# A change to a kernel

A Trainium2 kernel in raw Bass. Each change is traced through the code before it is run; then its result is given, and at the end why.

## The inputs

From the reference program:

~~~python
D_MODEL = 1024
BATCH = 1
SEQ = 256
DEPTH = 2
N_MIXERS = 2
SSM_EXPAND = 2
SSM_D_INNER = SSM_EXPAND * D_MODEL
SSM_HEADDIM = 64
SSM_N_HEADS = SSM_D_INNER // SSM_HEADDIM
SSM_N_GROUPS = 8
SSM_HEADS_PER_GROUP = SSM_N_HEADS // SSM_N_GROUPS
SSM_D_STATE = 128
SSM_CONV_K = 4
SSM_CHUNK = 128
SSM_CONV_DIM = SSM_D_INNER + 2 * SSM_N_GROUPS * SSM_D_STATE
SSM_IN_DIM = SSM_D_INNER + SSM_CONV_DIM + SSM_N_HEADS
ATTN_HEAD_DIM = 64
ATTN_N_HEADS = D_MODEL // (2 * ATTN_HEAD_DIM)
ATTN_V_DIM = 2 * ATTN_HEAD_DIM
ATTN_QKV_DIM = 3 * D_MODEL
ROT_DIM = ATTN_HEAD_DIM // 4
ROPE_THETA = 500000.0
Q_BLOCK = 128
MOE_GROUPS = 4
MOE_EXPERTS_PER_GROUP = 8
MOE_N_EXPERTS = MOE_GROUPS * MOE_EXPERTS_PER_GROUP
MOE_TOP_K = 2
MOE_D_FF = 512
MOE_BLOCK = 128
DEEPNORM_ALPHA = (2 * DEPTH) ** 0.25
DEEPNORM_BETA = (8 * DEPTH) ** -0.25
NORM_EPS = 1e-5
N_SSM_LAYERS = (DEPTH + N_MIXERS - 1) // N_MIXERS
N_ATTN_LAYERS = DEPTH // N_MIXERS
N_META = 16
EXPAND = 2
BLOCK = 128
def setup_inputs(seed=0):
    out = dict(first_inputs(seed))
    for name, value in second_inputs(seed + 1).items():
        if name != "x":
            out[name + "_2"] = value
    return out
def setup_inputs(seed=0):
    import zlib
    import numpy as np
    out = dict(_drawn_inputs(seed))
    spreads = {}
    factors = {'ssm_d': 5.437,
     'ssm_norm_w': 3.256,
     'attn_lam_k2': 3.53,
     'attn_subln_w': 5.825,
     'norm_g_2': 6.636,
     'mla_g_q_lat_2': 8.0,
     'mla_g_kv_lat_2': 8.0,
     'mla_g_qn_2': 8.0,
     'mla_g_kn_2': 8.0,
     'swa_g_qn_2': 8.0,
     'swa_g_kn_2': 8.0,
     'swa_sink_2': 8.0,
     'lru_b_a_2': 64.0,
     'lru_b_x_2': 63.924,
     'lru_conv_b_2': 8.0}
    for name, (base, spread) in spreads.items():
        noise = np.random.default_rng([zlib.crc32(name.encode()), seed]).standard_normal(out[name].shape)
        drawn = base * np.exp(spread * noise) if base else spread * noise
        out[name] = jnp.asarray(drawn.astype(out[name].dtype))
    for name, factor in factors.items():
        out[name] = (out[name] * factor).astype(out[name].dtype)
    return out
~~~

## The kernel

This version passes the check below. Parts that the changes do not touch are left out, as marked.

~~~python
import itertools
import math
from contextlib import ExitStack
import numpy as np
import concourse.bass as bass
from concourse import mybir
ALU = mybir.AluOpType
ACT = mybir.ActivationFunctionType
AXX = mybir.AxisListType.X
F32 = mybir.dt.float32
BF16 = mybir.dt.bfloat16
I32 = mybir.dt.int32
# ... lines 13 to 16 left out
NE = 32
# ... lines 18 to 22 left out
LI = 0.8 - 0.6 * math.exp(-0.3)
COLS = {}
# ... lines 25 to 31 stand in the diff
ROWS = {}
_n = 0
# ... lines 34 to 38 left out
class Sig:
    def __init__(self, sem, keys, after=None):
        self.sem, self.keys, self.raised, self.after = sem, list(keys), 0, after
# ... lines 42 to 46 left out
    def up(self, *key):
        assert self.keys[self.raised] == key, (self.keys[self.raised], key)
        assert not self.after or self.after.raised == len(self.after.keys)
        self.raised += 1
        return self.sem, 1
# ... lines 52 to 56 left out
    def up(self):
        self.n += 1
        return self.sem, 1
# ... lines 60 to 65 left out
        before, self.gone[id(b)], self.at[key] = self.gone.get(id(b)), gone, b
# ... lines 67 to 76 left out
def each(*ranges):
    return list(itertools.product(*ranges))
def bc(ap, axis, n):
    a = ap.unsqueeze(axis)
    s = list(a.shape)
    s[axis] = n
    return a.broadcast_to(s)
# ... lines 84 to 102 left out
def build(nc, A, out):
    ctx = ExitStack()
    with ctx:
# ... lines 106 to 109 left out
        def sig(name, *ranges):
            return Sig(sem(name), each(*ranges))
        def then(before, *ranges):
            return Sig(before.sem, each(*ranges), before)
        ps = [ctx.enter_context(nc.psum_tensor(f"ps{i}", [128, 512], F32)) for i in range(8)]
        ring_t = sb("ring", [128, NSLOT, 4096])
        acum_rows = nc.dram_tensor("acum_rows", (32, 256), F32, kind="Internal").ap()
        cF = sb("cF", [128, 3, 128])
        ident, triu, triS = cF[:, 0, :], cF[:, 1, :], cF[:, 2, :]
# ... lines 119 to 121 left out
        ones = sb("ones", [128, 128])
# ... lines 123 to 126 left out
        posi = sb("posi", [128, 2], I32)
        wrt = sb("wrt", [128, 2, 8, 36])
# ... lines 129 to 135 stand in the diff
        work = sb("work", [128, 7680])
        small = sb("small", [128, 704])
        def C(name, i=0, n=1):
            b = COLS[name][0]
            return col[:, b + i:b + i + n]
# ... lines 141 to 143 left out
        def hrows(t):
            return h[:, t, :] if t < 2 else hm
# ... lines 146 to 152 left out
                i = e.matmul(bout, lhs(k), rhs(k), start=start and k == ks[0], stop=stop and k == ks[-1])
            return i
# ... lines 155 to 161 stand in the diff
        turned = Sig(sem("turned"), [(s, t, n) for s in ("x0", "m0", "f0", "m1") for t in range(2) for n in range(2)])
        xT_in = Sig(sem("xT_in"), [k for k in turned.keys if k[0] != "x0" or k[2] == 0])
        ln_var, ln_rs = Sig(sem("ln_var"), NORMS), Sig(sem("ln_rs"), NORMS)
        ln_out = Sig(sem("ln_out"), [k + (i,) for k in NORMS for i in range(2)])
        lg_mm = sig("lg_mm", range(2), range(2))
# ... lines 167 to 171 left out
        mm_conv, conv = sig("mm_conv", G8, range(2)), sig("conv", G8, range(2))
        mm_z, zs_in, cs_in = sig("mm_z", G8), sig("zs_in", G8), sig("cs_in", G8)
        tr_x, mm_cb, xd_in, Bl_in = sig("tr_x", G8), sig("mm_cb", G8), sig("xd_in", G8), sig("Bl_in", G8)
        mm_seg, acT_in, dec_d = sig("mm_seg", range(2)), sig("acT_in", range(1)), sig("dec_d", G8, range(2))
        rows_out, rows_in = sem("rows_out"), [sem("rows_in0"), sem("rows_in1")]
        x_in, first_in = [sem("x_in"), rows_out], [sem("first_in"), small_in]
        dec_e, dec_in = sig("dec_e", G8, range(2)), sig("dec_in", G8)
# ... lines 179 to 181 left out
        y_norm, tr_y, ygT_in = sig("y_norm", G8), sig("tr_y", G8), sig("ygT_in", G8)
        out_mm = sig("out_mm", (0, 8), range(2), range(2))
        L2, P16 = range(2), range(NE // 2)
        rank_mm, cnt_mm, ranked, flagged = (sig(n, L2) for n in ("rank_mm", "cnt_mm", "ranked", "flagged"))
        listed, weighted = sig("listed", L2, (0, 1) + tuple(range(2, NE // 2, 2))), sig("weighted", L2, P16)
        hb1_in, rest_in, hb2_in, hb3_in = (sig(n, L2) for n in ("hb1_in", "rest_in", "hb2_in", "hb3_in"))
        swt_mm, swt_in = sig("swt_mm", L2, P16), sig("swt_in", L2, P16)
        gat_mm, xg0, xg1 = sig("gat_mm", L2, P16, range(2)), sig("xg0", L2, P16), sig("xg1", L2, P16)
        silu_in, hs_in = sig("silu_in", L2, P16), sig("hs_in", L2, P16)
        gate_mm, up_mm = sig("gate_mm", L2, P16, range(2)), sig("up_mm", L2, P16, range(2))
# ... lines 192 to 197 stand in the diff
        lp_in, lam_mm, lam_e = (sig(n, range(1)) for n in ("lp_in", "lam_mm", "lam_e"))
        QKV = [(0, w, t) for t in range(2) for w in range(3)] + [(1, 2, 0)] + [
# ... lines 200 to 205 left out
        qkT_in = Sig(sem("qkT_in"), qkT_mm.keys)
# ... lines 207 to 210 left out
        ao_mm = sig("ao_mm", range(2), range(2), range(2))
        spl_abs, spl_ln = then(dt_abs, range(1)), then(dt_ln, range(1))
        ZR = [(0, 2), (0, 0), (0, 1), (1, 2), (1, 0), (1, 1)]
        z_sq, z_var, z_rs = Sig(y_sq.sem, ZR, y_sq), Sig(y_var.sem, ZR, y_var), Sig(sem("z_rs"), ZR)
        mz_in, mzT_in = then(ygT_in, range(1)), then(cs_in, range(1))
        mx_in = then(mzT_in, range(1))
        z_in = Sig(y_norm.sem, ZR[1:], y_norm)
        z_mm = Sig(tr_y.sem, [k + (n,) for k in ZR for n in range(2 if k[0] or k[1] < 2 else 1)], tr_y)
        zT_in = Sig(gated.sem, [k + (n,) for k in ZR[1:] for n in range(2)], gated)
        lat_mm = Sig(out_mm.sem, each((2, 0, 1), range(2)), out_mm)
# ... lines 221 to 230 left out
        pk_in = Sig(sem("pk_in"), [k for k in pq_in.keys if k[0] < 5])
# ... lines 232 to 242 left out
        ev_mm, ev_in, mv_in = sig("ev_mm", U8, range(2)), sig("ev_in", U8, range(2)), then(acT_in, range(1, 4))
        EO = [(0, 0, t, i) for t in range(2) for i in range(2)] + [(0, 8, 0, 0), (0, 8, 1, 0), (0, 0, 2, 0)] + [
            (0, 8, 0, 1), (0, 8, 1, 1), (0, 8, 2, 0)] + [
            (1, k, t, 0) for k in (0, 8) for t in ((2, 0, 1) if k else range(3))]
        eo_mm = Sig(sem("eo_mm"), EO)
# ... lines 248 to 254 stand in the diff
        class Ring:
            def __init__(self):
# ... lines 257 to 274 left out
            def before(self, *key):
                return self.chunks[key][2]
        ring = Ring()
# ... lines 278 to 338 left out
        segr, acT = lnb, zs[0:32, 0, 0, :]
        xde, Bl, S0 = m(256), m(128), m(256)
        m = Arena(small, 704)
        st, mv, rs_ = m(2, 2, 6), m(2, 2), m(2)
        m(2)
        gl, el, mk, wg, rk, oh, tmp = m(2, 8), m(2, 32), m(2, 32), m(2, 32), m(2, 32), m(2, 32), m(2, 32)
# ... lines 345 to 350 stand in the diff
        xgT, sg, hs, hT = m(2, 8, 256), m(512), m(512), m(4, 128)
        rest = xgT[:, 1].rearrange("p k n -> p (k n)").rearrange("p (t n) -> p t n", t=2)
# ... lines 353 to 357 left out
        pf, lp, lam = m(2), m(2), m(4)
# ... lines 359 to 404 left out
        oacc = [[ps[2], ps[3]], [ps[7], ps[5]]]
        ab, eb, ob = Banks(ps), Banks(ps), Banks(ps)
        def tensor_warm(e, bank, n):
            for i in range(n):
                e.matmul(bank[:, :], identb, negU.rearrange("p a b -> p (a b)"), start=True, stop=True)
# ... lines 410 to 439 left out
        def tensor_scan(e, g, part):
# ... lines 441 to 457 left out
            elif part == 1:
# ... lines 459 to 467 left out
                e.wait_ge(*xd_in(g))
# ... lines 469 to 472 left out
            elif part == 2:
                e.wait_ge(*dec_in(g))
# ... lines 475 to 490 left out
        def tensor_out(e, k0, t, n):
# ... lines 492 to 495 left out
            if k0 == 0 and t == 1:
                e.wait_ge(*(zs_in(7) if n == 0 else dec_d(7, 1)))
# ... lines 498 to 500 left out
            project(e, oacc[t][n][:, :], lambda k: ygT[:, k, t * 128:(t + 1) * 128], lambda k: wv[:, k - k0, :],
                    range(k0, k0 + 8), start=k0 == 0, stop=k0 == 8).then_inc(*out_mm.up(k0, t, n))
        def tensor_router(e, l, bank, turn, idle):
            s = f"m{l}"
# ... lines 505 to 538 stand in the diff
                e.wait_ge(*hb1_in(l))
                e.wait_ge(*hb2_in(l))
# ... lines 541 to 546 stand in the diff
                    e.wait_ge(*(ys1 if i else ys0)(l, 0 if s < 4 else s - 3))
                for k in range(4 if s < 2 else 2):
# ... lines 549 to 559 left out
        def tensor_turn_w(e, l, p):
            e.wait_ge(*weighted(l, p))
            if p:
                e.wait_ge(*silu_in(l, p - 1))
            for t in range(2):
                last = e.transpose(swt_b(p)[:, t * 128:(t + 1) * 128], SW[:, p % 2, t, :], ident)
            last.then_inc(*swt_mm.up(l, p))
        def tensor_hidden(e, l, p):
# ... lines 568 to 572 left out
            for name, b, done in (("mg", gate_b, gate_mm), ("mu", up_b, up_mm)):
# ... lines 574 to 577 left out
                for a in range(2):
# ... lines 579 to 582 left out
                    for k in range(4):
                        for j in range(2):
# ... lines 585 to 590 stand in the diff
            e.wait_ge(*hs_in(l, p))
            for f in range(4):
                last = e.transpose(th_b[:, f * 128:(f + 1) * 128], hs[:, f * 128:(f + 1) * 128], ident)
# ... lines 594 to 608 left out
        def tensor_spread(e, l, p):
            e.wait_ge(*swt_in(l, p))
            for x, y in each(range(2), range(2)):
# ... lines 612 to 616 left out
                    last.then_inc(*last_mm.up(l, n, t))
            if p < NE // 2 - 1:
# ... lines 619 to 625 stand in the diff
                    tensor_spread(e, l, p - 1)
                if p == 1:
# ... lines 628 to 636 left out
            crowded(e, l, tensor_crowded, x_pe, X_PE, x_go_pe, v)
            tensor_spread(e, l, NE // 2 - 1)
        X_PE = [(t, what) for t in range(2) for what in ("u", "T", "d0", "d1")]
        X_DVE = [(t, what) for t in range(2) for what in ("x", "h", "hT")] + [(2, "shift"), (2, "back")]
# ... lines 641 to 669 stand in the diff
                last.then_inc(*xp.up(t, "u"))
                e.wait_ge(*xd(t, "h"))
                for f in range(4):
                    last = e.transpose(ps[2][:, f * 128:(f + 1) * 128], hx[:, f * 128:(f + 1) * 128], ident)
# ... lines 674 to 685 left out
        def vector_crowded(e, l, i, x):
# ... lines 687 to 695 left out
            e.tensor_copy(wtmp[:, :, 0:31], wres[:, :, 1:32]).then_inc(*xd.up(2, "shift"))
            e.wait_ge(*xd(2, "shift"))
            e.tensor_copy(wres[:, :, 0:31], wtmp[:, :, 0:31]).then_inc(*xd.up(2, "back"))
        def sync_crowded(e, l, i, x):
# ... lines 700 to 707 stand in the diff
            if ks[0] == 0:
                b, gone = ab.take(("qkv", hg, w, t), qkv_in(hg, w, t))
# ... lines 710 to 712 left out
            last = project(e, ab["qkv", hg, w, t][:, :], lambda k: xT[:, k, t * 128:(t + 1) * 128],
# ... lines 714 to 1161 left out
        def tensor_odd_first(e, name, c0, c1):
            e.wait_ge(*ring("ow", 0))
            wv = kview(8, 512)(ring.view("ow", 0))
            done, gone_in, skip = (oc_mm, oc_in, 0) if name == "oc" else (og_mm, og_in, 16)
# ... lines 1166 to 1288 left out
            tensor_router(e, 1, banks[0:2], banks[2:4], ab["acc", 0, 0])
            rank_b.append(ab["acc", 0, 1])
            count_b.append(banks[3])
            tensor_ranks(e, 1, rank_b[1], count_b[1], ab["acc", 0, 0])
# ... lines 1293 to 1299 left out
        def scalar_load_ln(e, i):
            e.dma_start(lnb[:, :, :], A["lnp"][i:i + 1, :, :].broadcast_to([128, 2, 1024])).then_inc(ln_in, 16)
# ... lines 1302 to 1314 left out
        def scalar_mamba(e):
# ... lines 1316 to 1320 left out
            e.activation(t1, t1, ACT.Exp, scale=-1.0).then_inc(*as_.up())
            e.wait_ge(*as_())
            e.activation(t2, t1, ACT.Ln, bias=1.0).then_inc(*dt_ln.up(0))
            e.wait_ge(*acT_in(0))
            e.dma_start(acum_rows, acT).then_inc(rows_out, 16)
            e.wait_ge(*dte_d(0))
            e.activation(dte, dte, ACT.Exp).then_inc(*as_.up())
            e.activation(expa, acum, ACT.Exp).then_inc(*expa_e.up(0))
            scalar_cs(e, 0)
            e.wait_ge(rows_out, 32)
# ... lines 1331 to 1333 left out
            for g in range(8):
# ... lines 1335 to 1337 left out
                e.copy(Bl, ps[1][:, 0:128]).then_inc(*Bl_in.up(g))
                for t in range(2):
                    e.wait_ge(*dec_d(g, t))
# ... lines 1341 to 1346 left out
                e.copy(S0, ps[6][:, 0:256]).then_inc(*S0_in.up(g))
                e.wait_ge(*gated(g))
                e.activation(xD[:, 0], yv[:, 0], ACT.Square, accum_out=ssq[:, 0:1]).then_inc(*as_.up())
# ... lines 1350 to 1354 left out
                e.activation(ygT[:, 2 * g, :], ps[4][:, 0:256], ACT.Copy, scale=C("norm_w", 2 * g)).then_inc(*as_.up())
                e.activation(ygT[:, 2 * g + 1, :], ps[4][:, 256:512], ACT.Copy,
                             scale=C("norm_w", 2 * g + 1)).then_inc(*ygT_in.up(g))
            e.wait_ge(late, 64)
            e.wait_ge(*mm_off(6))
            e.activation(cs[0:16, 0].rearrange("p a b -> p (a b)"), hm[0:16], ACT.Square, scale=1.0 / 32,
                         accum_out=mst[0:16, 0:1]).then_inc(*z_sq.up(0, 2))
            e.wait_ge(*z_rs(0, 2))
            e.activation(hm[0:16], hm[0:16], ACT.Copy, scale=mst[0:16, 0:1]).then_inc(*mz_in.up(0))
        def scalar_mixed(e, l, turn):
# ... lines 1365 to 1384 stand in the diff
            k = 4 * (s % 2) + 2 * i
            return xgT[:, s // 2 % 2, k:k + 2, :]
        def scalar_gathered(e, l, s):
            e.wait_ge(*gat_mm(l, s, 1))
            e.copy(gathered(s, 1), row_b[1][:, :].rearrange("p (k n) -> p k n", k=4 if s < 2 else 2)
                   ).then_inc(*xg1.up(l, s))
        def scalar_turned_w(e, l, p):
            e.wait_ge(*swt_mm(l, p))
            if p > 1:
# ... lines 1394 to 1399 stand in the diff
            e.wait_ge(*rest_in(l))
            e.copy(hb[:, 1], rest).then_inc(*hb2_in.up(l))
            for p in P16:
# ... lines 1403 to 1411 left out
                e.copy(hT, th_b[:, :].rearrange("p (f s) -> p f s", f=4)).then_inc(*hT_in.up(l, p))
# ... lines 1413 to 1422 left out
                e.copy(ys[:, 512:1024], row_b[1][:, :]).then_inc(*ys1.up(l, p))
            crowded(e, l, scalar_crowded, x_act, X_ACT, x_go_act, v)
        def scalar_qkv(e, hg, w, t):
            e.wait_ge(*qkv_mm(hg, w, t))
            e.copy((qs, ks_, vs_[hg])[w][:, t, :], ab["qkv", hg, w, t][:, :]).then_inc(*qkv_in.up(hg, w, t))
        def scalar_turned_qk(e, hg, w):
            for hp in range(2):
                e.wait_ge(*qkT_mm(hg, w, hp))
                e.copy((qT, kT)[w][hg][:, 2 * hp:2 * hp + 2, :],
                       ab["qkT", hg, w, hp][:, :].rearrange("p (j t) -> p j t", j=2)).then_inc(*qkT_in.up(hg, w, hp))
        HALF = (slice(0, 128), slice(128, 384))
        def scalar_scores(e, hd):
            i = hd % 2
            e.wait_ge(*sc_max(hd))
            for c in range(2):
                b = ab["sc", hd, c]
                e.activation(ae[i][:, c, 0:128], b[:, 0:128], ACT.Exp, bias=mxs[i][:, c, 0:1], scale=64 ** -0.5,
                             accum_out=sums[i][:, c, 0:1]).then_inc(*as_.up())
                e.activation(ae[i][:, c, 128:384], b[:, 128:384], ACT.Exp, bias=mxs[i][:, c, 1:2], scale=64 ** -0.5,
                             accum_out=sums[i][:, c, 1:2]).then_inc(*sc_exp.up(hd, c))
        def scalar_turned_p(e, hd):
            e.wait_ge(*pT_mm(hd))
            e.copy(aT[hd % 2], ab["pT", hd][:, 0:384].rearrange("p (a b) -> p a b", a=3)).then_inc(*pT_in.up(hd))
        def scalar_values(e, hd):
            b = ab["av", hd]
            e.wait_ge(*av_mm(hd))
            e.copy(osb[:, hd % 4], b[:, 0:256].rearrange("p (t e) -> p t e", t=2)).then_inc(*as_.up())
# ... lines 1450 to 1558 left out
        def scalar_even_scores(e, u, j):
            e.wait_ge(*es_max(u, j))
            for t in range(3):
                r, b = (mrows(j), eb["es", u, 0, 2]) if t == 2 else (slice(0, 128), eb["es", u, j, t])
                e.activation(es[j][r, t, :], b[r, 0:272], ACT.Exp, bias=mxn[j][r, t:t + 1],
                             scale=128 ** -0.5 if u >= 4 else 192 ** -0.5,
# ... lines 1565 to 1658 left out
        def scalar_odd(e):
            scalar_odd_gate(e, 0)
            for cb in range(8):
# ... lines 1662 to 1671 left out
                for dst, scale, done in ((tt[i], spl, lt_in), (aa[i], sp3, la_in)):
                    for j, r in each(range(2), range(2)):
                        at = 16 * r + 2 * cb + j
                        a = e.activation(dst[:, j, r, 16 * r:272], rr[i][:, j, r, 16 * r:272], ACT.Tanh if done is lt_in else ACT.Exp,
                                         scale=scale[:, at:at + 1])
# ... lines 1677 to 1711 left out
        def vector_mamba(e):
# ... lines 1713 to 1739 left out
            for g in range(8):
# ... lines 1741 to 1769 left out
                for t in range(2):
                    e.wait_ge(*dec_e(g, t))
                    e.tensor_tensor(dec[:, t], dec[:, t], bc(ps[1][:, 128 + 128 * t:256 + 128 * t], 1, 4),
                                    ALU.mult).then_inc(*(vs.up() if t == 0 else dec_in.up(g)))
# ... lines 1774 to 1778 left out
                e.wait_ge(*xd_in(g))
                e.tensor_tensor(yv, ps[0][:, :].rearrange("p (t n) -> p t n", t=2), xD, ALU.add).then_inc(*yv_in.up(g))
                e.wait_ge(*mm_off(g))
                e.tensor_tensor(xde.rearrange("p (h q) -> p h q", h=4),
                                ps[6][:, 0:256].rearrange("p (h q) -> p h q", h=4),
                                bc(expa[:, 1, hs_], 2, 64), ALU.mult).then_inc(*off_in.up(g))
# ... lines 1785 to 1796 left out
        def vector_residual(e, t, n, acc, done):
            hh = h[:, t, n * 512:(n + 1) * 512]
            e.wait_ge(*done(t, n))
            e.scalar_tensor_tensor(out=hh, in0=hh, scalar=ALPHA, in1=acc[n][:, :], op0=ALU.mult,
                                   op1=ALU.add).then_inc(*vs.up())
        def vector_stats(e, t, n):
            e.wait_ge(*vs())
            e.bn_stats(st[:, t, n, :], h[:, t, n * 512:(n + 1) * 512]).then_inc(*vs.up())
        def vector_ln(e, s, t, acc, done):
            for n in range(2):
                vector_residual(e, t, n, acc, done)
                vector_stats(e, t, n)
            vector_ln_var(e, s, t)
            vector_ln_rest(e, s, t)
        def vector_ln_var(e, s, t):
            e.wait_ge(*vs())
            e.bn_aggr(mv[:, t, :], st[:, t, :, :].rearrange("p a b -> p (a b)")).then_inc(*vs.up())
            e.wait_ge(*vs())
            e.tensor_scalar(rs_[:, t:t + 1], mv[:, t, 1:2], EPS1, None, ALU.add).then_inc(*ln_var.up(s, t))
        def vector_ln_gain(e, s, t):
            e.wait_ge(ln_in, 16 * (1 + ("m0", "f0", "m1", "f1").index(s)))
# ... lines 1818 to 1832 stand in the diff
            e.max_index(mi[:, t, :].bitcast(U32), mx[:, t, :], x).then_inc(*vs.up())
            e.wait_ge(*vs())
            e.tensor_copy(fi[:, t, :], mi[:, t, :].bitcast(U32)).then_inc(*vs.up())
            e.wait_ge(*vs())
        def vector_route(e, l, bank):
            iota = R("iota")
            e.memset(gl, LOW).then_inc(*vs.up())
            for t in range(2):
# ... lines 1841 to 1847 stand in the diff
                                ALU.subtract).then_inc(*vs.up())
# ... lines 1849 to 1856 stand in the diff
                e.wait_ge(*vs())
                e.scalar_tensor_tensor(out=mk[:, t, :], in0=iota[:, 0:32], scalar=fe[:, t, 1:2], in1=mk[:, t, :],
# ... lines 1859 to 1864 stand in the diff
            e.tensor_reduce(s4[:, :, 1], gl[:, :, 0:4], AXX, ALU.add).then_inc(*vs.up())
            e.tensor_tensor(oh, iota32, bc(fe[:, :, 1], 2, 32), ALU.is_equal).then_inc(*vs.up())
# ... lines 1867 to 1870 left out
            e.tensor_tensor(tmp, mk, oh, ALU.subtract).then_inc(*vs.up())
# ... lines 1872 to 1875 left out
            e.tensor_tensor(wg, tmp, bc(s4[:, :, 6], 2, 32), ALU.mult).then_inc(*vs.up())
            e.wait_ge(*vs())
            e.tensor_tensor(oh, oh, bc(s4[:, :, 7], 2, 32), ALU.mult).then_inc(*vs.up())
            e.wait_ge(*vs())
            e.tensor_tensor(wg, wg, oh, ALU.add).then_inc(*routed.up(l))
# ... lines 1881 to 1898 left out
        def vector_gathered(e, l, s):
            e.wait_ge(*gat_mm(l, s, 0))
            e.tensor_copy(gathered(s, 0), row_b[0][:, :].rearrange("p (k n) -> p k n", k=4 if s < 2 else 2)
                          ).then_inc(*xg0.up(l, s))
        def vector_moe(e, l):
# ... lines 1904 to 1908 left out
            e.wait_ge(*vs())
# ... lines 1910 to 1918 stand in the diff
            e.wait_ge(*cnt_mm(l))
            e.tensor_reduce(flag, count_b[l][:, 0:32], AXX, ALU.max).then_inc(*vs.up())
# ... lines 1921 to 1925 left out
            e.tensor_tensor(rest, h[:, 0:2, :], hb[:, 0], ALU.subtract).then_inc(*rest_in.up(l))
# ... lines 1927 to 1929 left out
            e.tensor_tensor(hb[:, 2], rest, hb[:, 1], ALU.subtract).then_inc(*hb3_in.up(l))
# ... lines 1931 to 1957 left out
        def vector_wrap(e, i):
# ... lines 1959 to 1962 left out
            e.tensor_scalar(a2, a2, MG, None, ALU.subtract).then_inc(*vs.up())
# ... lines 1964 to 2013 left out
            e.tensor_tensor(lp[:, 0:1], C("lamv", 0), C("lamv", 1), ALU.mult).then_inc(*vs.up())
            e.tensor_tensor(lp[:, 1:2], C("lamv", 2), C("lamv", 3), ALU.mult).then_inc(*lp_in.up(0))
# ... lines 2016 to 2091 left out
        def vector_norm(e, i, u):
            T = 2 if 0 < u < 4 else 3
# ... lines 2094 to 2107 left out
            c_, s_ = bc(ct[:, 0:T], 2, 2), bc(st_[:, 0:T], 2, 2)
# ... lines 2109 to 2125 left out
        def vector_even_scores(e, u, j):
            wide = u >= 4
            scale = 128 ** -0.5 if wide else 192 ** -0.5
# ... lines 2129 to 2173 left out
        def vector_even(e):
            def done(t, n):
# ... lines 2176 to 2250 left out
        def vector_odd_conv(e, cb):
# ... lines 2252 to 2254 left out
            for j in range(2):
# ... lines 2256 to 2259 left out
                for tap, (d0, d1, s0, s1) in ((0, (2, 272, 0, 270)), (1, (1, 272, 0, 271)), (3, (0, 271, 1, 272))):
# ... lines 2261 to 2263 left out
                    a.then_inc(*(oc_in.up(cb, j) if tap == 3 else vs.up()))
        def vector_odd_square(e, cb):
            i = cb % 2
            e.wait_ge(*lt_in(cb))
            if cb:
                e.wait_ge(*sq_in(cb - 1))
# ... lines 2270 to 2272 left out
            e.scalar_tensor_tensor(out=flat(tt[i]), in0=flat(tu), scalar=1.0, in1=flat(tt[i]), op0=ALU.add,
                                   op1=ALU.mult).then_inc(*sq_in.up(cb))
        def vector_odd_scan(e, cb):
# ... lines 2276 to 2278 left out
            e.tensor_tensor(flat(tt[i]), flat(tt[i]), flat(ii[i]), ALU.mult).then_inc(*b_in.up(cb))
            e.wait_ge(*b_in(cb))
            e.wait_ge(*la_in(cb))
            if cb:
                e.wait_ge(*y_in(cb - 1))
# ... lines 2284 to 2294 left out
            e.tensor_tensor(yT[:, 2 * cb:2 * cb + 2, real], hf[:, :, 0, real], sgt[i][:, :, real],
                            ALU.mult).then_inc(*y_in.up(cb))
# ... lines 2297 to 2311 left out
                    e.wait_ge(*oo_mm(8, n, t))
                    e.tensor_tensor(hh, hh, eb["oo", t, n][:, :], ALU.add).then_inc(*oo_in.up(n, t))
# ... lines 2314 to 2330 stand in the diff
            vector_odd(e)
        def pool_rsqrt(e, x, before, done):
# ... lines 2333 to 2335 left out
            e.wait_ge(*before)
            e.tensor_tensor(x, x, n[0:x.shape[0]], ALU.pow).then_inc(*done)
        def gpsimd(e):
# ... lines 2339 to 2352 left out
            e.memset(hm, 0.0).then_inc(*hm_zero.up(0))
# ... lines 2354 to 2362 left out
            for u in range(5):
                T = 2 if 0 < u < 4 else 3
                if u:
                    pool_rsqrt(e, s2[0][:, 0:T], nr_var(0, u), nr_rs.up(0, u))
                if u < 4:
                    e.wait_ge(*kp_in(0))
                    e.wait_ge(*pk_mm(u, T - 1))
                    e.tensor_copy(UK[:, 0:T, :, 128:192], bc(kp[:, 0:T], 2, 2)).then_inc(*kp_u.up(u))
# ... lines 2371 to 2377 left out
            for cb in range(8):
                e.wait_ge(*lr_in(cb, 7))
                e.wait_ge(*oc_in(cb, 1))
                e.tensor_tensor(ii[cb % 2], ii[cb % 2], bc(xc[cb % 2], 2, 2), ALU.mult).then_inc(*ix_in.up(cb))
        def sync_load(e, w, *key):
            if ring.before(*key):
                e.wait_ge(*ring.before(*key))
            e.dma_start(ring.view(*key)[:, 0:w.shape[-1]], w).then_inc(ring(*key)[0], 16)
        def sync_moe(e, l):
# ... lines 2387 to 2394 stand in the diff
            e.wait_ge(*dn_mm(l, NE // 2 - 1, 1))
            crowded(e, l, sync_crowded, None, None, x_go_sp, e.value_load(flag(l)))
        def sync(e):
# ... lines 2398 to 2409 left out
            for g in range(1, 8):
                sync_load(e, A["w_xz"][g - 1], "w", g)
                if g == 1:
                    e.dma_start(hm[0:16], A["meta"]).then_inc(late, 16)
                    e.dma_start(posi[:, :], A["pos"]).then_inc(late, 16)
                    e.dma_start(wrt[:, :, :, :].rearrange("p l k n -> p (l k n)"), A["wr"]).then_inc(late, 16)
# ... lines 2416 to 2472 left out
def host_layout(I):
# ... lines 2474 to 2496 left out
    def put(name, a):
        b, w = COLS[name]
        a = np.asarray(a).reshape(w, -1).T
        col[:a.shape[0], b:b + w] = a
    put("conv_w", I["ssm_conv_w"][0].reshape(4, 32, 128).transpose(1, 0, 2))
    put("conv_b", I["ssm_conv_b"][0])
    put("norm_w", I["ssm_norm_w"][0])
    put("subln", I["attn_subln_w"][0])
    put("ng0", I["norm_g_2"][0])
    put("ng1", I["norm_g_2"][1])
    put("gq", I["mla_g_q_lat_2"][0])
    put("gkv", I["mla_g_kv_lat_2"][0])
    put("lconv_w", I["lru_conv_w_2"][0].reshape(4, 16, 128).transpose(1, 0, 2))
    put("lconv_b", I["lru_conv_b_2"][0])
# ... lines 2511 to 2516 stand in the diff
    inv = np.power(f(500000.0), -np.arange(0, 16, 2, dtype=f) / f(16)).astype(f)
    for name, a in (("dt_bias", I["ssm_dt_bias"]), ("a_log", I["ssm_a_log"]), ("ssm_d", I["ssm_d"]),
                    ("mgq", I["mla_g_qn_2"]), ("mgk", I["mla_g_kn_2"]), ("sgq", I["swa_g_qn_2"]),
                    ("sgk", I["swa_g_kn_2"]), ("sink", I["swa_sink_2"]), ("inv", inv),
# ... lines 2521 to 2524 left out
    D["pos"] = c(I["positions"].reshape(2, 128).T.astype(np.int32))
# ... lines 2526 to 2571 left out
def kernel(**inputs):
# ... lines 2573 to 2575 left out
    I = {k: np.asarray(v) for k, v in inputs.items()}
# ... lines 2577 to 2587 left out
~~~

## The check

Each version is built for the chip and then run in the instruction-level simulator with its race detector on. The run must end, and the outputs must be finite and agree with the reference within bounds. A version can fail by a data race, a semaphore race, a deadlock, NaN or inf, wrong values, a read of memory that it has not written, or a refusal by the build. The simulator fills memory that was never written with NaN and refuses most reads of bytes that still belong to an earlier tile.

## Change 1, to the kernel above

~~~diff
--- before.py
+++ after.py
@@ -25,7 +25,7 @@
 _n = 0
 for _name, _w in (("conv_w", 128), ("conv_b", 32), ("norm_w", 16), ("subln", 1), ("ng0", 8), ("ng1", 8),
                   ("gq", 3), ("gkv", 2), ("lconv_w", 64), ("lconv_b", 16), ("ba", 32), ("bx", 32),
-                  ("lam", 32), ("lamv", 4)):
+                  ("lam", 32), ("lamv", 4), ("lb0", 8), ("lb1", 8)):
     COLS[_name] = (_n, _w)
     _n += _w
 NCOL = _n
@@ -129,7 +129,6 @@
         h = sb("h", [128, 2, 1024])
         xl = sb("xl", [128, 4096])
         xT, hm = xl[:, 0:3072].rearrange("p (k t) -> p k t", k=8), xl[:, 3072:4096]
-        xT_rows = nc.dram_tensor("xT_rows", (128, 3072), F32, kind="Internal").ap()
         mzT = sb("mzT", [128, 8, 16])
         lnb = sb("lnb", [128, 2, 1024])
         big = sb("big", [128, 16 * 272])
@@ -155,7 +154,7 @@
         G8, U8, H8 = range(8), range(8), range(8)
         ident_in = sem("ident_in")
         consts, late, ln_in, small_in, stored = sem("consts"), sem("late"), sem("ln_in"), sem("small_in"), sem("stored")
-        zeroed = sig("zeroed", ("ones", "xT"))
+        zeroed = sig("zeroed", ("ones",))
         vs, as_, gs = Steps(sem("dve_step")), Steps(sem("act_step")), Steps(sem("pool_step"))
         xT_v = sig("xT_v", range(2))
         NORMS = [(s, t) for s in ("m0", "f0", "m1", "f1") for t in range(2)]
@@ -192,6 +191,7 @@
         th_mm, hT_in, dn_mm = sig("th_mm", L2, P16), sig("hT_in", L2, P16), sig("dn_mm", L2, P16, range(2))
         ys0, ys1, spr_mm = sig("ys0", L2, P16), sig("ys1", L2, P16), sig("spr_mm", L2, P16[:-1])
         last_mm = Sig(sem("last_mm"), [(l, n, t) for l, t, n in each(L2, range(2), range(2))])
+        gained = then(conv, L2, ("w", 0, 1))
         x_pe, x_dve, x_act, x_dma = sem("x_pe"), sem("x_dve"), sem("x_act"), sem("x_dma")
         x_arrived, x_go_pe, x_go_act, x_go_sp = sem("x_arrived"), sem("x_go_pe"), sem("x_go_act"), sem("x_go_sp")
         ang_in, trig = sig("ang_in", range(2)), sig("trig", range(2))
@@ -248,7 +248,7 @@
         eo_in = Sig(sem("eo_in"), [(0, 0), (0, 1), (0, 2), (1, 2), (1, 0), (1, 1)])
         oc_mm, og_mm, lr_mm = then(mm_conv, G8, range(2)), then(mm_z, G8, range(2)), then(tr_x, G8, G8)
         oo_mm = then(mm_cb, (0, 8), range(2), range(2))
-        oc_in, sq_in, b_in, y_in = then(conv, G8, range(2)), then(xd_in, G8), then(dec_d, G8), then(dec_in, G8)
+        oc_in, sq_in, b_in, y_in = then(gained, G8, range(2)), then(xd_in, G8), then(dec_d, G8), then(dec_in, G8)
         oo_in = then(yv_in, range(2), range(2))
         og_in, lr_in, lt_in = then(zs_in, G8, range(2)), then(mx_in, G8, G8), then(Bl_in, G8)
         la_in, rt_in, ix_in = then(dec_e, G8), then(S0_in, G8), then(y_rs, G8)
@@ -345,6 +345,8 @@
         gm, mx, mi, fi, s4 = m(2, 4), m(2, 8), m(2, 8), m(2, 8), m(2, 8)
         mxg, fe = m(2, 8), m(2, 8)
         wres, wtmp = m(2, 32), m(2, 32)
+        wsum = wtmp.rearrange("p t e -> p (t e)")[:, 0:36]
+        shift = oh.rearrange("p t e -> p (t e)")[:, 0:36]
         m = Arena(work, 7680)
         S, SW, SWT = m(2, 2, 128), m(2, 2, 128), m(2, 2, 128)
         Sb = m(512).bitcast(BF16).rearrange("p (i t n) -> p i t n", i=2, t=2)
@@ -505,34 +507,35 @@
             if l == 0:
                 e.wait_ge(late, 64)
             for t in range(2):
-                if t:
-                    if l == 0:
-                        e.wait_ge(*mzT_in(0))
-                    tensor_warm(e, idle, 4 if l else 2)
                 for n in range(2):
-                    e.wait_ge(*ln_out(s, t, n))
+                    e.wait_ge(*(gained(l, n) if t else ln_out(s, t, n)))
                     tensor_turn(e, s, t, n, turn[n])
-                if l == 0 and t == 0:
-                    e.wait_ge(*mz_in(0))
-                    for k in range(8):
-                        last = e.transpose(idle[:, k * 16:k * 16 + 16], hm[0:16, k * 128:(k + 1) * 128],
-                                           ident[0:16, 0:16])
-                    last.then_inc(*z_mm.up(0, 2, 0))
+                if t == 0:
+                    e.wait_ge(*gained(l, "w"))
+                    e.matmul(bank[0][:, 64:100], ones[:, :], wsum, start=True, stop=True)
                 for n in range(2):
                     e.wait_ge(*xT_in(s, t, n))
                     last = project(e, bank[t][:, 0:36], lambda k: xT[:, k, t * 128:(t + 1) * 128],
                                    lambda k: wrt[:, l, k, :], range(4 * n, 4 * n + 4), start=n == 0, stop=n == 1)
                 last.then_inc(*lg_mm.up(l, t))
+            if l == 0:
+                e.wait_ge(*mz_in(0))
+                for k in range(8):
+                    last = e.transpose(idle[:, k * 16:k * 16 + 16], hm[0:16, k * 128:(k + 1) * 128],
+                                       ident[0:16, 0:16])
+                last.then_inc(*z_mm.up(0, 2, 0))
         def tensor_ranks(e, l, bank, counts, idle):
             e.wait_ge(*chosen(l, 0))
             e.matmul(bank[:, 0:32], triS, mk[:, 0, :], start=True, stop=True)
             e.matmul(bank[:, 32:64], ones[:, :], mk[:, 0, :], start=True, stop=False)
             e.matmul(counts[:, 0:32], ones[:, :], mk[:, 0, :], start=True, stop=False)
-            tensor_warm(e, idle, 5)
+            if l == 0:
+                e.wait_ge(*mzT_in(0))
+            tensor_warm(e, idle, 3)
             e.wait_ge(*chosen(l, 1))
             e.matmul(bank[:, 32:64], triS, mk[:, 1, :], start=False, stop=True).then_inc(*rank_mm.up(l))
             e.matmul(counts[:, 0:32], ones[:, :], mk[:, 1, :], start=False, stop=True).then_inc(*cnt_mm.up(l))
-            tensor_warm(e, idle, 6)
+            tensor_warm(e, idle, 4)
         def tensor_gather(e, l, s):
             e.wait_ge(*listed(l, s if s < 2 else s // 2 * 2))
             if s == 2:
@@ -541,6 +544,8 @@
                 e.wait_ge(*hb3_in(l))
             for i in range(2):
                 b = row_b[i]
+                if s == 0:
+                    e.wait_ge(*ln_out(f"m{l}", 1, i))
                 if s:
                     e.wait_ge(*(xg1 if i else xg0)(l, 0 if s == 1 else 2 if s == 3 else s - 1))
                 if s > 1:
@@ -585,6 +590,8 @@
                             last = e.matmul(b[64 * j:64 * j + 64, :], x[:, 4 * a + k, 64 * j:64 * j + 64],
                                             w[:, 4 * j + k, :], start=a + k == 0, stop=a + k == 4)
                     last.then_inc(*done.up(l, p, a))
+                    if name == "mg" and p + a == 0:
+                        tensor_turn_w(e, l, 0)
                 if p == NE // 2 - 1 and name == "mg":
                     tensor_spread(e, l, p - 1)
         def tensor_turn_h(e, l, p):
@@ -619,7 +626,6 @@
                 last.then_inc(*spr_mm.up(l, p))
         def tensor_moe(e, l):
             tensor_gather(e, l, 0)
-            tensor_turn_w(e, l, 0)
             for p in P16:
                 tensor_hidden(e, l, p)
                 if 0 < p < NE // 2 - 1:
@@ -641,29 +647,49 @@
         X_ACT = [(t,) for t in range(2)]
         def flag(l):
             return flags[:, l:l + 1][0:1, 0:1].bitcast(I32)
+        def meet(e, own, n, go):
+            if n:
+                e.wait_ge(own, n)
+            if go is not None:
+                e.sem_inc(x_arrived, 1)
+                e.wait_ge(go, 1)
+                e.sem_clear(go)
+            else:
+                e.wait_ge(x_arrived, 3)
+                for s in (x_pe, x_dve, x_act, x_dma, x_arrived):
+                    e.sem_clear(s)
+                for s in (x_go_pe, x_go_act, x_go_sp):
+                    e.sem_inc(s, 1)
         def crowded(e, l, body, own, keys, go, v):
-            paired = body is sync_crowded
+            paired, turns = body is sync_crowded, body is tensor_crowded or body is scalar_crowded
             with e.If(v):
+                if body is tensor_crowded:
+                    tensor_turn_again(e)
+                if body is scalar_crowded:
+                    scalar_turned_again(e)
+                meet(e, own, 4 if turns else 0, go)
                 with e.Fori(0, NE // 2 if paired else NE) as i:
                     for j in range(2 if paired else 1):
                         body(e, l, i, j)
-                        if own is not None:
-                            e.wait_ge(own, len(keys))
-                        if go is not None:
-                            e.sem_inc(x_arrived, 1)
-                            e.wait_ge(go, 1)
-                            e.sem_clear(go)
-                        else:
-                            e.wait_ge(x_arrived, 3)
-                            for s in (x_pe, x_dve, x_act, x_dma, x_arrived):
-                                e.sem_clear(s)
-                            for s in (x_go_pe, x_go_act, x_go_sp):
-                                e.sem_inc(s, 1)
+                        meet(e, own, 0 if own is None else len(keys), go)
+        def tensor_turn_again(e):
+            for t, n in each(range(2), range(2)):
+                if t + n:
+                    e.wait_ge(x_act, 2 * t + n)
+                for k in range(4):
+                    c = (4 * n + k) * 128
+                    last = e.transpose(ps[0][:, k * 128:k * 128 + 128], h[:, t, c:c + 128], ident)
+                last.then_inc(x_pe, 1)
+        def scalar_turned_again(e):
+            for t, n in each(range(2), range(2)):
+                e.wait_ge(x_pe, 2 * t + n + 1)
+                e.copy(xT[:, 4 * n:4 * n + 4, t * 128:(t + 1) * 128],
+                       ps[0][:, :].rearrange("p (k t) -> p k t", k=4)).then_inc(x_act, 1)
         spare = [tuple(sorted(set(range(NSLOT)) - {ring.chunks[k][0] for k in a})) for a in AHEAD]
         def tensor_crowded(e, l, i, x):
             xp, xd = Sig(x_pe, X_PE), Sig(x_dve, X_DVE)
             wgv, wuv, wdv = (kview(8, 512)(ring_t[:, n, :]) for n in spare[l])
-            e.wait_ge(x_dma, 64)
+            e.wait_ge(x_dma, 48)
             for t in range(2):
                 for b, wv in ((ps[0], wgv), (ps[1], wuv)):
                     last = project(e, b[:, :], lambda k: xT[:, k, t * 128:(t + 1) * 128], lambda k: wv[:, k, :], range(8))
@@ -700,8 +726,7 @@
             for n, w in zip(spare[l], (A["wg"], A["wu"], A["wd"])):
                 e.dma_start(ring_t[:, n, :].rearrange("p (a n) -> p a n", a=2), w[l][bass.ds(i, 1)]
                             .rearrange("b a p n -> p (b a) n")[:, :, 2048 * x:2048 * x + 2048]).then_inc(x_dma, 16)
-            e.dma_start(xl[:, 0:3072], xT_rows).then_inc(x_dma, 16)
-            e.wait_ge(x_dma, 64)
+            e.wait_ge(x_dma, 48)
         def tensor_qkv(e, hg, w, t, ks=range(8)):
             if t == 0:
                 e.wait_ge(*ring("qkv", hg, w))
@@ -1365,20 +1390,17 @@
             for t in range(2):
                 for n in range(2):
                     scalar_turned(e, f"m{l}", t, n, turn[n])
-                if l == 0 and t == 0:
-                    e.wait_ge(*z_mm(0, 2, 0))
-                    for k in range(8):
-                        e.activation(mzT[:, k, :], ps[6][:, k * 16:k * 16 + 16], ACT.Copy,
-                                     scale=C("ng0", k)).then_inc(*(mzT_in.up(0) if k == 7 else as_.up()))
-            e.wait_ge(*xT_in(f"m{l}", 1, 1))
             if l == 0:
-                e.wait_ge(*zeroed("xT"))
-            e.dma_start(xT_rows, xl[:, 0:3072]).then_inc(rows_out, 16)
-            scalar_load_ln(e, 2 * l + 1)
+                e.wait_ge(*z_mm(0, 2, 0))
+                for k in range(8):
+                    e.activation(mzT[:, k, :], ps[6][:, k * 16:k * 16 + 16], ACT.Copy,
+                                 scale=C("ng0", k)).then_inc(*(mzT_in.up(0) if k == 7 else as_.up()))
             e.wait_ge(*g_sub(l))
             e.activation(gl[:, :, 0:4], gl[:, :, 0:4], ACT.Exp).then_inc(*g_exp.up(l))
             e.wait_ge(*e_sub(l))
             e.activation(s4[:, :, 4], s4[:, :, 3], ACT.Exp).then_inc(*e_exp.up(l))
+            e.wait_ge(*ln_out(f"m{l}", 1, 1))
+            scalar_load_ln(e, 2 * l + 1)
         def gathered(s, i):
             if s < 2:
                 return xgT[:, 0, 4 * i:4 * i + 4, 128 * s:128 * s + 128]
@@ -1394,6 +1416,7 @@
                 e.wait_ge(*spr_mm(l, p - 2))
             e.copy(SWT[:, p % 2, :, :], swt_b(p)[:, 0:256].rearrange("p (t n) -> p t n", t=2)).then_inc(*swt_in.up(l, p))
         def scalar_moe(e, l):
+            e.wait_ge(*ln_out(f"m{l}", 1, 1))
             e.copy(hb[:, 0], h[:, 0:2, :]).then_inc(*hb1_in.up(l))
             scalar_gathered(e, l, 0)
             scalar_turned_w(e, l, 0)
@@ -1818,15 +1841,32 @@
             for c_ in (slice(0, 512), slice(512, 1024)):
                 e.scalar_tensor_tensor(out=h[:, t, c_], in0=h[:, t, c_], scalar=mv[:, t, 0:1], in1=lnb[:, 0, c_],
                                        op0=ALU.subtract, op1=ALU.mult).then_inc(*vs.up())
-        def vector_ln_bias(e, s, t):
+        def vector_ln_bias(e, s, t, ns=(0, 1)):
             e.wait_ge(*vs())
             e.wait_ge(*ln_rs(s, t))
-            for n, c_ in enumerate((slice(0, 512), slice(512, 1024))):
+            for n in ns:
+                c_ = slice(512 * n, 512 * n + 512)
                 e.scalar_tensor_tensor(out=h[:, t, c_], in0=h[:, t, c_], scalar=rs_[:, t:t + 1], in1=lnb[:, 1, c_],
                                        op0=ALU.mult, op1=ALU.add).then_inc(*ln_out.up(s, t, n))
         def vector_ln_rest(e, s, t):
             vector_ln_gain(e, s, t)
             vector_ln_bias(e, s, t)
+        def vector_ln_mixed(e, l, acc, done):
+            s = f"m{l}"
+            vector_ln(e, s, 0, acc[0], done)
+            w8 = work[:, 0:288].rearrange("p (k n) -> p k n", k=8)
+            e.tensor_tensor(w8, wrt[:, l], bc(C(f"lb{l}", 0, 8), 2, 36), ALU.mult).then_inc(*vs.up())
+            e.wait_ge(*vs())
+            e.tensor_reduce(wsum, w8.rearrange("p k n -> p n k"), AXX, ALU.add).then_inc(*gained.up(l, "w"))
+            for n in range(2):
+                vector_residual(e, 1, n, acc[1], done)
+                vector_stats(e, 1, n)
+            vector_ln_var(e, s, 1)
+            e.wait_ge(ln_in, 16 * (1 + 2 * l))
+            for n in range(2):
+                c_ = slice(512 * n, 512 * n + 512)
+                e.scalar_tensor_tensor(out=h[:, 1, c_], in0=h[:, 1, c_], scalar=mv[:, 1, 0:1], in1=lnb[:, 0, c_],
+                                       op0=ALU.subtract, op1=ALU.mult).then_inc(*gained.up(l, n))
         def vector_largest(e, t, x, mx, mi, fi):
             e.max(mx[:, t, :], x).then_inc(*vs.up())
             e.wait_ge(*vs())
@@ -1841,7 +1881,15 @@
                 lg = bank[t][:, 0:36]
                 e.wait_ge(*lg_mm(l, t))
                 e.wait_ge(*vs())
-                e.tensor_copy(gl[:, t, 0:4], lg[:, 0:4]).then_inc(*vs.up())
+                if t == 0:
+                    e.tensor_copy(shift, bank[0][:, 64:100]).then_inc(*vs.up())
+                    e.tensor_copy(gl[:, t, 0:4], lg[:, 0:4]).then_inc(*vs.up())
+                else:
+                    e.wait_ge(*ln_rs(f"m{l}", 1))
+                    e.scalar_tensor_tensor(out=gl[:, 1, 0:4], in0=lg[:, 0:4], scalar=rs_[:, 1:2],
+                                           in1=shift[:, 0:4], op0=ALU.mult, op1=ALU.add).then_inc(*vs.up())
+                    e.scalar_tensor_tensor(out=tmp[:, 1, :], in0=lg[:, 4:36], scalar=rs_[:, 1:2],
+                                           in1=shift[:, 4:36], op0=ALU.mult, op1=ALU.add).then_inc(*vs.up())
                 e.wait_ge(*vs())
                 vector_largest(e, t, gl[:, t, :], mxg, mi, fi)
                 e.tensor_scalar(gm[:, t, :], iota[:, 0:4], fi[:, t, 0:1], 1.0, ALU.is_equal,
@@ -1849,8 +1897,8 @@
                 e.wait_ge(*vs())
                 e4 = el[:, t, :].rearrange("p (g e) -> p g e", g=4)
                 e.scalar_tensor_tensor(out=e4, in0=bc(gm[:, t, :], 2, 8), scalar=-LOW,
-                                       in1=lg[:, 4:36].rearrange("p (g e) -> p g e", g=4), op0=ALU.mult,
-                                       op1=ALU.add).then_inc(*vs.up())
+                                       in1=(tmp[:, 1, :] if t else lg[:, 4:36]).rearrange("p (g e) -> p g e", g=4),
+                                       op0=ALU.mult, op1=ALU.add).then_inc(*vs.up())
                 e.wait_ge(*vs())
                 vector_largest(e, t, el[:, t, :], mx, mi, fe)
                 e.tensor_scalar(mk[:, t, :], iota[:, 0:32], fe[:, t, 0:1], None, ALU.is_equal).then_inc(*vs.up())
@@ -1859,6 +1907,7 @@
                                        op0=ALU.is_equal, op1=ALU.add).then_inc(*chosen.up(l, t))
             e.tensor_tensor(gl[:, :, 0:4], gl[:, :, 0:4], bc(mxg[:, :, 0], 2, 4), ALU.subtract).then_inc(*g_sub.up(l))
             e.tensor_tensor(s4[:, :, 3], mx[:, :, 1], mx[:, :, 0], ALU.subtract).then_inc(*e_sub.up(l))
+            vector_ln_bias(e, f"m{l}", 1, (0,))
         def vector_gates(e, l):
             iota32 = bc(R("iota")[:, 0:32], 1, 2)
             e.wait_ge(*g_exp(l))
@@ -1910,9 +1959,10 @@
             e.tensor_scalar(rk, rk, 1.0, None, ALU.subtract).then_inc(*ranked.up(l))
             e.wait_ge(*ranked(l))
             vector_lists(e, l, 0)
+            vector_ln_bias(e, f"m{l}", 1, (1,))
             vector_gates(e, l)
+            vector_gathered(e, l, 0)
             vector_weights(e, l, 0)
-            vector_gathered(e, l, 0)
             e.scalar_tensor_tensor(out=wres.rearrange("p t e -> p (t e)"), in0=rk.rearrange("p t e -> p (t e)"),
                                    scalar=CAP - 0.5, in1=wg.rearrange("p t e -> p (t e)"), op0=ALU.is_gt,
                                    op1=ALU.mult).then_inc(*vs.up())
@@ -2314,17 +2364,14 @@
         def vector(e):
             e.memset(ones[:, :], 1.0).then_inc(*zeroed.up("ones"))
             e.memset(halves[:, :], -0.5).then_inc(*vs.up())
-            e.memset(xT[:, :, 256:384], 0.0).then_inc(*zeroed.up("xT"))
             vector_mamba(e)
             e.wait_ge(*z_sq(0, 2))
             e.tensor_scalar(mst[0:16, 0:1], mst[0:16, 0:1], EPS2, None, ALU.add).then_inc(*z_var.up(0, 2))
-            for t in range(2):
-                vector_ln(e, "m0", t, oacc[t], lambda t, n: out_mm(8, t, n))
+            vector_ln_mixed(e, 0, oacc, lambda t, n: out_mm(8, t, n))
             vector_route(e, 0, (ps[0], ps[2]))
             vector_moe(e, 0)
             vector_attention(e)
-            for t in range(2):
-                vector_ln(e, "m1", t, [ab["acc", t, n] for n in range(2)], lambda t, n: ao_mm(1, t, n))
+            vector_ln_mixed(e, 1, [[ab["acc", t, n] for n in range(2)] for t in range(2)], lambda t, n: ao_mm(1, t, n))
             vector_route(e, 1, (ab["lg0",], ab["lg1",]))
             vector_moe(e, 1)
             vector_even(e)
@@ -2387,8 +2434,6 @@
             for p in P16:
                 for name, w in (("mg", A["wg"]), ("mu", A["wu"]), ("md", A["wd"])):
                     for a in range(2):
-                        if ring.before(name, l, p, a) == lg_mm(l, 1):
-                            e.wait_ge(rows_out, 16 * (l + 3))
                         sync_load(e, w[l, p, a], name, l, p, a)
         def sync_crowds(e, l):
             e.wait_ge(*flagged(l))
@@ -2511,6 +2556,8 @@
     put("ba", I["lru_b_a_2"][0])
     put("bx", I["lru_b_x_2"][0])
     put("lam", I["lru_lambda_2"][0])
+    put("lb0", I["ln_mix_b"][0])
+    put("lb1", I["ln_mix_b"][1])
     put("lamv", np.stack([I[n][0] for n in ("attn_lam_q1", "attn_lam_k1", "attn_lam_q2", "attn_lam_k2")]))
     D["col"] = col
     row = np.zeros((1, NROW), f)
~~~

### Trace

1. Hunks in order.
 - COLS gains lb0 and lb1 (8 columns each in `col`).
 - DRAM `xT_rows` goes; `zeroed` loses key "xT".
 - `gained` is chained on `conv`'s semaphore, and `oc_in` is rechained after it.
 - `wsum` views `wtmp`; `shift` views `oh`.
 - tensor_router: t=1 turns wait on `gained`, a ones matmul goes to `bank[0][:, 64:100]`, and the meta transposes move to the end.
 - tensor_ranks: new `mzT_in` wait, fewer warm matmuls.
 - tensor_gather: waits on `ln_out(.,1,i)`.
 - tensor_hidden calls `tensor_turn_w(e, l, 0)` between the two halves of "mg"; tensor_moe drops it.
 - crowded: `meet`, plus turning h again through ps[0]; x_dma threshold 64 becomes 48.
 - scalar_mixed is reordered; scalar_moe gains a wait on `ln_out`.
 - Vector: `vector_ln_mixed`, route, late bias, gathered before weights. The xT memset goes.
 - sync loses the `rows_out` wait. host_layout fills lb0 and lb1.

2. Algebra. For t=1 the turned rows hold (h-mean)*gain. Logits should be rs*(x'W) + bW. `w8 = wrt[:, l] * lb` is [128,8,36]; the reduce over k gives `wsum[p,n]`. The ones matmul sums over p and gives every output row bW. `put("lb0", ...)` reshapes to (8,128).T, so column k, row p holds b[128k+p], the split that the transposes of columns `(4n+k)*128` use. Route applies `rs_[:, 1:2]` and `shift`. Each scalar_tensor_tensor has one PSUM input (`lg`) and one SBUF input, so it is legal. The values agree.

3. Who wrote `wrt` before vector reads it at l=0? It arrives on `late`, and no vector wait on `late` is printed there. But `vector` does `e.wait_ge(*z_sq(0, 2))` first, and scalar raises z_sq after `e.wait_ge(late, 64)`. Ordered. The `col` load and vector's wait for it are left out; only NCOL grows, by 64 bytes per partition.

4. Sem counts. `gained` keys are (0,w),(0,0),(0,1),(1,w),(1,0),(1,1); vector raises w after t=0, then n=0,1, so `up` matches. Double chaining already occurs (`mzT_in` on `cs_in`, `mx_in` on `mzT_in`), so offsets through two levels are supported. `oc_in` follows in vector_odd, after both layers. Printed waits on rows_out above 32 were only the removed `16 * (l + 3)`, so the two removed increments strand nothing printed.

5. Ones matmul in bank[0]. Its start clears the written bits of the bank, but no group is open there. The following project starts at n=0 on columns 0:36; the Trainium skill's PSUM page says a start clears bits and not data, so 64:100 survives. `lg_mm(l, 0)` sits on a later matmul, and matmuls complete in order, so vector's copy to `shift` sees it. During t=1 vector reads bank[1] only. The ones matmul waits `gained(l, "w")`.

6. Same-engine dependencies on vector. In vector_ln_mixed, bn_aggr is followed by a vs() wait before ln_var, so mv is visible to the gain step. `lnb` is awaited with `16 * (1 + 2 * l)`: 16 and 48, which equals index m0=0 and m1=2. `gained` raises no vs step, so is the later bias safe in reading h? Route waits `lg_mm(l, 1)`, which tensor raises after gained(l,0) and gained(l,1) and after its transposes read h. Both RAW and WAR close. `shift` and `tmp` are followed by vs() waits; `oh` is rewritten only in vector_gates. `rs_` is awaited through ln_rs(m,1).

7. lnb reload. scalar_load_ln moves behind `ln_out(f"m{l}", 1, 1)`, raised after bias half 1, which follows half 0. Does a cycle form? Vector reaches bias(1) after rank_mm and vector_lists(0); tensor_ranks waits chosen and, at l=0, mzT_in. Scalar raises mzT_in before its g_sub wait, from z_mm(0,2,0), which tensor raises at the end of the router. Scalar raises g_exp and e_exp before waiting ln_out(1,1). No cycle. Meta: the ps[6] read by scalar finishes before tensor_warm, through `mzT_in(0)`; that `idle` is ps[6] at l=0 rests on a call left out.

8. gather and weights. tensor_gather(0) needs listed(0) and ln_out(1,i); hb1, which comes from scalar after ln_out(1,1), is awaited only at s == 2. Vector then waits gat_mm(l,0,0) in vector_gathered before weights(0); gather needs no weights. Tensor runs "mg" a=0 with xg0, then waits weighted(0), which vector raises next; scalar_turned_w(0) follows scalar_gathered(0). gate_mm(0,0,1) waits for no later scalar step that is printed. No deadlock.

9. Bank of swt_b(0). The inserted transposes fall inside gate_b's accumulation: `start=a + k == 0` at a=0, a=1 still to come. If swt_b(0) were in gate_b's bank, the transpose would clear its bits and the a=0 half's sum would be lost. For p>0, turn_w waits silu_in(p-1), so sharing with gate_b is conceivable then; but swt_b takes p, and its definition is left out. The printed lines do not show a shared bank for p=0.

10. work[:, 0:288]. At write time t=1 projections may still run (out_mm(8,1,*) or ao_mm(1,1,*)). They read ygT, or attention's turned output, placed in lines left out. S begins at work offset 0; vector writes S later on the same queue. For layer 0, z_sq and out_mm(8,0,1) have ended the printed scan work. For layer 1 the placement is not shown.

11. Crowded branch. tensor_turn_again raises x_pe 1..4, and waits x_act 1..3 before reusing ps[0]. scalar waits 1..4 and raises x_act 4. Both wait 4 in `meet`, arrive, and vector clears after three arrivals; sync arrives with nothing outstanding. Each go sem is waited and cleared before the next raise, which needs another arrival. x_dma: three loads give 48. h is final, because tensor waited ln_out(1,1) in gather. Whether ps[0] has been read out before the first turn depends on left-out lines before `crowded`.

12. The removed memset. xT columns 256:384 were zeroed and awaited by the dump to `xT_rows`; the only printed wait on zeroed("xT") is the removed one. Later readers of t=2 columns have writers in zT_in and mx_in, with bodies left out. wsum over wtmp: the next printed write is the crowded shift, after vector's wait on `lg_mm(l, 0)`, and layer 1's wsum is written behind a vs() wait. This closes.

13. Weighing. No printed line yields a failure. The riskiest new access is the in-place bias on h for t=1 after the turned gain; route's `e.wait_ge(*lg_mm(l, t))` closes it. Open risks are swt_b(0) sharing gate_b and work[0:288] in layer 1 (a race), neither shown. The forecast is a pass.

Verdict before the run: it passes the check (chance of passing: 69 in 100).

### Result

The version failed with a data race.

~~~text
RaceCondition: Single-core race (core 0)
WRITE(xl) without proper synchronization with prior op READ(xl) which is PE instruction #712, but this WRITE is only synchronized with PE instructions through #711. The current op is SDMA packets on HWDGE queue of SP (qSPDynamicHW) engines 0,1,2,3,4,5,6,7,8,9,10,11,12,13,14,15 (#36 on engine 0).
Prior Instruction I-906 :  PE Matmult wait:S[ygT_in]>=9 out=[dt.float32@ps6_set:[[512, 128], [1, 16]]] in=[dt.float32@cF_set:[[384, 16], [1, 16]], dt.float32@xl_set+3072:[[4096, 16], [1, 128]]] start_tensor_calc=True stop_tensor_calc=True is_transpose=True tile_size=(32, 128) tile_position=(0, 0) 
Current Instruction I-7020 :  SP DMACopy wait:S[lg_mm]>=2 out=[dt.float32@xl_set:[[4096, 128], [1, 4096]]] in=[dt.float32@in_wu_set+1048576:[[4096, 128], [1, 4096]]] queue=qSPDynamicHW mode=Copy oob_is_err=True cce_op=AluOpType.bypass single_packet=False ant_dge_precooked=True  update:S[rows_in0]+=16
~~~

## Trying a fix

The current instruction I-7020, an SP DMA, overwrites all 4096 columns of xl with an "mu" chunk after only S[lg_mm]>=2. The prior instruction I-906 is PE #712: a transpose of `hm[0:16, ...]`, which starts at column 3072 of xl, into ps6. Synchronization reaches #711, likely the matmul that raises `lg_mm(0, 1)`. The change moved the `if l == 0:` meta block of tensor_router behind that raise, so the ring's release no longer covers hm; it also removed the rows_out wait before such loads. A repair has to order the layer-0 load after `z_mm(0, 2, 0)`, raised by the last of the eight transposes. Waiting in sync_moe keeps the transposes late; moving them before `lg_mm(0, 1)` would also do but would undo that placement. Layer 1 has no such block.

~~~diff
--- before.py
+++ after.py
@@ -2435,4 +2435,6 @@
                 for name, w in (("mg", A["wg"]), ("mu", A["wu"]), ("md", A["wd"])):
                     for a in range(2):
+                        if l == 0 and ring.before(name, l, p, a) == lg_mm(l, 1):
+                            e.wait_ge(*z_mm(0, 2, 0))
                         sync_load(e, w[l, p, a], name, l, p, a)
         def sync_crowds(e, l):
~~~

The condition is the one the removed rows_out wait used, so it should select the load into xl that the router's last projection releases. PE raises z_mm(0, 2, 0) after all eight reads of hm, and it waits only for mz_in, which needs no expert load, so no cycle appears. Later increments of that semaphore shown are on PE behind this one. The remaining risk is a second fault in what had not run yet, chiefly work[:, 0:288] in layer 1, whose earlier users are left out. Chance of passing: 72 in 100.

The patched version passed the check.

The pass confirms that waiting `z_mm(0, 2, 0)` before the layer-0 loads into `xl` cures the race, and no second fault showed. The late placement of the transposes stays. The patch gives up the overlap of those loads, and of any queued behind them on SP, with the transposes of `hm`. That its condition selects the first load into `xl` rests on the ring's left-out lines; the later ones follow the wait on SP. The patched version was not run on a chip.

## Why change 1 failed

Matmuls complete in program order, so a wait on the last transpose's increment covers all eight; the Trainium skill's overview agrees that engines synchronize only through semaphores. Before the change, PE order put the transposes ahead of the raise, and scalar issued the dump behind the removed wait only after `z_mm(0, 2, 0)`. A chip could overwrite `hm` mid-read and corrupt the meta rows, depending on timing (not run).

The trace in hindsight. Step 7 stopped short. It followed the moved transposes for their output, "the ps[6] read by scalar finishes before tensor_warm", and never asked who next writes their input `hm`. Step 4 closed the removed sync wait by counting: "the two removed increments strand nothing printed". It did not ask what else that wait held back. Step 13's "No printed line yields a failure" was therefore false, and its list of risks left out the next write to `hm`.

The printed code pointed to it, though the ring's slot assignment is left out and only the message's `out` operand shows the write to `xl` outright. The deleted `if ring.before(name, l, p, a) == lg_mm(l, 1):` singles out loads released by the router's last projection and holds them for a DMA that reads `xl[:, 0:3072]`, so such a load overwrites `xl`. `xl` is 4096 wide, as is a ring slot, and `hm` is its tail.

The lines behind the open risks of steps 9 and 10, `swt_b(0)` beside `gate_b` and `work[:, 0:288]` in layer 1, stand unchanged in the patched version, which passed the simulator.

To carry over. When reads are moved behind the instruction whose semaphore frees a shared buffer, check every alias of that buffer, input operands included, against the next writer's wait. When a wait is removed, list all the accesses it ordered, not only the one it was named for.
